# A change to a kernel

A Trainium2 kernel in raw Bass. Each change is traced through the code before it is run; then its result is given, and at the end why.

## The inputs

From the reference program:

~~~python
D_MODEL = 1024
BATCH = 1
SEQ = 256
DEPTH = 2
HEAD_DIM = 64
N_HEADS = D_MODEL // HEAD_DIM
N_HEADS_A = N_HEADS // 2
N_KV_A = N_HEADS_A // 4
N_HEADS_B = N_HEADS - N_HEADS_A
D_FF = 4 * D_MODEL
GRID_W = 64
AXIAL_THETA = 10000.0
ROPE_THETA = 500000.0
ROPE_DIM = HEAD_DIM // 4
BLOCK_Q = 128
DILATED_PATTERNS = ((128, 1), (512, 4), (2048, 16))
NORM_EPS = 1e-6
NEG_INF = -1e30
QA_W = N_HEADS_A * HEAD_DIM
KVA_W = N_KV_A * HEAD_DIM
QB_W = N_HEADS_B * HEAD_DIM
IN_W = QA_W + 2 * KVA_W + 3 * QB_W
MIX_W = QA_W + QB_W
D_MIX = D_MODEL
A_HEADS = (3 * D_MIX) // (8 * HEAD_DIM)
A_WIDTH = A_HEADS * HEAD_DIM
IDX_HEADS = 4
IDX_DIM = HEAD_DIM
DSA_TOPK_MAX = 256
B_HEADS = D_MIX // (4 * HEAD_DIM)
B_QK_DIM = HEAD_DIM // 2
B_WIDTH = B_HEADS * HEAD_DIM
SUBLN_EPS = 1e-5
C_HEADS = A_HEADS
C_WIDTH = C_HEADS * HEAD_DIM
MOBA_BLOCK = 256
MOBA_TOPK = 3
ROPE_FRACTION = 4
MAX_POS_OFFSET = 1024
Q_BLOCK = 128
MOBA_Q_BLOCK = 32
D_FF_2 = 2816
N_EXPERTS = 8
TOP_K_EXPERTS = 2
def setup_inputs(seed=0):
    out = dict(first_inputs(seed))
    for name, value in second_inputs(seed + 1).items():
        if name != "x":
            out[name + "_2"] = value
    return out
def setup_inputs(seed=0):
    import zlib
    import numpy as np
    out = dict(_drawn_inputs(seed))
    spreads = {}
    factors = {'q_norm': 4.516,
     'k_norm': 4.526,
     'out_norm_a': 2.868,
     'out_norm_b': 3.338,
     'diff_lambda_2': 8.0,
     'diff_subln_2': 8.0,
     'b_ada_2': 2.916,
     'g_attn_2': 8.0,
     'g_ffn_2': 7.713,
     'g_final_2': 5.496}
    for name, (base, spread) in spreads.items():
        noise = np.random.default_rng([zlib.crc32(name.encode()), seed]).standard_normal(out[name].shape)
        drawn = base * np.exp(spread * noise) if base else spread * noise
        out[name] = __import__('jax').numpy.asarray(drawn.astype(out[name].dtype))
    for name, factor in factors.items():
        out[name] = (out[name] * factor).astype(out[name].dtype)
    return out
~~~

## The kernel

This version passes the check below. Parts that the changes do not touch are left out, as marked.

~~~python
from contextlib import ExitStack
import itertools
import numpy as np
import concourse.bass as bass
from concourse import mybir
F32 = mybir.dt.float32
F32R = mybir.dt.float32r
I32 = mybir.dt.int32
ALU = mybir.AluOpType
ACT = mybir.ActivationFunctionType
AX = mybir.AxisListType
P = 128
# ... lines 13 to 15 left out
KC = D // P
DEPTH = 2
HD = 64
HA, KVA, HB = 8, 2, 8
# ... lines 20 to 52 left out
PIECE = 2048
# ... lines 54 to 60 left out
for _name, _w in (("ident", P), ("ones", P), ("before", P), ("iota", P), ("dilated", TT * SEQ), ("causal", TT * SEQ),
# ... lines 62 to 78 left out
def constants():
# ... lines 80 to 86 left out
    put("ident", np.eye(P))
# ... lines 88 to 156 left out
def build(nc, A, out):
    ctx = ExitStack()
    with ctx:
# ... lines 160 to 200 left out
        ident, ones, before, iota = k_("ident"), k_("ones"), k_("before"), k_("iota")
# ... lines 202 to 221 left out
        bank = [ctx.enter_context(nc.psum_tensor(f"bank{i}", [P, COL], F32)) for i in range(8)]
# ... lines 223 to 236 left out
        tp_done, tpe_done, hh_done, hl_done = sem("tp_done"), sem("tpe_done"), sem("hh_done"), sem("hl_done")
# ... lines 238 to 282 left out
        MOE = 2 * DEPTH - 1
# ... lines 284 to 294 left out
        POOLED = {TILE0[l] + k for l in LAYERS for k in range(tiles_in(l) + len(OUT_TILES))
                  if k not in (range(6) if l == 0 else BY_DVE1 if l < DEPTH else BY_DVE2)} | {FF0[l] + k for l in LAYERS if l < MOE for k in range(2)}
# ... lines 297 to 356 left out
        ATT2_BANKS, FF2_BANKS = (6, 7, 2, 3), (2, 3, 4, 5)
# ... lines 358 to 370 left out
        def turned_at(k, banks):
            j = k % (KC // 2)
            return bank[(LOW_BANKS, banks)[k // (KC // 2)][j // 2]][:, (j % 2) * SEQ:(j % 2 + 1) * SEQ]
# ... lines 374 to 440 left out
        def gate_mul(dve, at, ntt, src, dst, banks):
            for t in range(ntt):
                dve.wait_ge(act_done, at + t + 1)
                dve.tensor_tensor(scr(dst + t * F_GATED, F_GATED), scr(src + t * F_GATED, F_GATED),
                                  banks[t][:, F_GATED:2 * F_GATED], ALU.mult).then_inc(sq_done, 1)
# ... lines 446 to 454 left out
        def _(sp):
# ... lines 456 to 472 left out
            def tile(parts):
                prev = ring.before_raw()
                t, s, _, _ = ring.next()
# ... lines 476 to 503 left out
            def ada_piece(l, k, n):
                to = scr(X_ADA + n * PIECE, PIECE)
# ... lines 506 to 509 left out
                sp.dma_start(to.unsqueeze(1), src[:, bass.ds(k, 1), n * PIECE:(n + 1) * PIECE]).then_inc(ada_in[n], 16)
# ... lines 511 to 517 left out
            for l in LAYERS:
# ... lines 519 to 558 left out
                elif l < MOE:
# ... lines 560 to 623 left out
        def _(pool):
# ... lines 625 to 662 left out
            def gain_tables(l):
# ... lines 664 to 668 left out
                for i in range(2):
                    g = qkg[:, l, i, :]
                    pool.tensor_tensor(g_tables[:, 2 * i], cos, g.unsqueeze(1).broadcast_to([P, TT, HD]), ALU.mult)
                    for t in range(TT):
                        gb = g.rearrange("p (b d) -> p b d", b=2)
                        sb_ = sin[:, t, :].rearrange("p (b d) -> p b d", b=2)
                        to = g_tables[:, 2 * i + 1, t].rearrange("p (b d) -> p b d", b=2)
                        for o, w in ((0, 16), (16, 0)):
                            ins = pool.tensor_tensor(to[:, :, o:o + 16], sb_[:, :, o:o + 16], gb[:, :, w:w + 16], ALU.mult)
                ins.then_inc(tab_done, 1)
            pool.wait_ge(half_d, 1)
            for l in LAYERS:
# ... lines 681 to 694 left out
                else:
# ... lines 696 to 703 left out
                    if l == MOE:
                        pool.wait_ge(av_done, UNIT0[l] + UNITS[l])
                        pool.memset(big[:, 0:TT * D], 0.0).then_inc(acc_zero, 1)
                    if l < MOE:
# ... lines 708 to 768 left out
        def _(dve):
# ... lines 770 to 779 left out
            def lo(n=TILE):
                t, s, q, _ = ring.next()
                dve.wait_ge(hi_done, t + 1)
                dve.tensor_tensor(w_lo[:, q, 0:n], raw(s)[:, 0:n], w_hi[:, q, 0:n].bitcast(F32), ALU.subtract).then_inc(lo_dve, 1)
            def pool_tiles(n):
                for _ in range(n):
                    ring.next()
            def norm(to=None):
# ... lines 788 to 795 left out
                for t in range(TT):
                    roots[0] += 1
                    dve.wait_ge(rstd_done, roots[0])
                    if to is None:
                        dve.tensor_scalar(h[:, t, :], x[:, t, :], stat[:, 2, t:t + 1], None, ALU.mult).then_inc(xn_done, 1)
                    else:
                        dve.scalar_tensor_tensor(to[:, t, :], x[:, t, :], stat[:, 2, t:t + 1], rowg[:, :], ALU.mult, ALU.mult
                                                 ).then_inc(xn_done, 1)
            sums, roots, turned, xns, updates, parted = [0], [0], [0], [0], [0], [0]
            def turn(gain, shift, banks):
# ... lines 806 to 810 left out
                for k in range(KC):
                    dve.wait_ge(tp_done, KC * m + k - k % 2 + 2)
                    src = bank[banks[k // 2]][:, (k % 2) * SEQ:(k % 2 + 1) * SEQ]
# ... lines 814 to 817 left out
            def low(b, gain, slot, banks):
                dve.wait_ge(hh_done, splits_before(turned[0]) + b + 1)
                for k in (2 * b, 2 * b + 1):
                    ins = dve.scalar_tensor_tensor(hT_lo[:, slot(k), :], turned_at(k, banks), gain(k),
# ... lines 822 to 835 left out
            def cross(add, gain, slot, banks, between=None):
# ... lines 837 to 839 left out
                low(0, gain, slot, banks)
                low(1, gain, slot, banks)
# ... lines 842 to 844 left out
                low(2, gain, slot, banks)
                low(3, gain, slot, banks)
# ... lines 847 to 906 left out
            def tables():
# ... lines 908 to 950 left out
                link(dve.tensor_tensor(own, ident, iota, ALU.mult))
# ... lines 952 to 978 left out
            for l in LAYERS:
# ... lines 980 to 997 left out
                elif l >= DEPTH:
                    turn(gated_gain(m, 0), shift_of(m, 0), ATT2_BANKS)
# ... lines 1000 to 1007 left out
                def masked_max(u):
                    for s in range(2):
# ... lines 1010 to 1015 left out
                        for t in range(TT):
                            to = sp_set(s, u)[:, t]
                            src = bank[SC[j % 3]][:, t * SEQ:(t + 1) * SEQ]
                            least = att[:, 1, j, t:t + 1]
                            if l < DEPTH and u >= B1:
                                a = 2 * (u - B1) + s
                                dve.tensor_scalar(to, src, nrq[:, a, t:t + 1], -TAKEN, ALU.mult, ALU.min, accum_out=least
                                                  ).then_inc(mx_done, 1)
                            else:
# ... lines 1025 to 1030 left out
                                dve.tensor_tensor_reduce(to, src, mask[:, t], -SCALE32 if is_diff(l, u) else -SCALE, -TAKEN,
# ... lines 1032 to 1062 left out
                if l < DEPTH:
# ... lines 1064 to 1098 left out
                    def key_rows():
# ... lines 1100 to 1107 left out
                        to = h[:, :, 0:2 * P].rearrange("p t (i d n) -> p t i d n", i=KVA, d=2)
                        for d in range(2):
                            ins = dve.tensor_tensor(to[:, :, :, d, :], v, r.broadcast_to([P, TT, KVA, HD]), ALU.mult)
# ... lines 1111 to 1120 left out
                    def scaled(c, t, o, banks):
                        at = x[:, t, c * COL:(c + 1) * COL]
                        return dve.scalar_tensor_tensor(at, bank[banks[c][t]][:, :], stat[:, 2, o + t:o + t + 1], at,
# ... lines 1124 to 1157 left out
                else:
# ... lines 1159 to 1264 left out
                    cross_gated(add_last, l < MOE)
                if l >= DEPTH:
                    ring.stage(3 if l < MOE else MORE_RAW, 3, 1)
                ring.mark()
                if l < MOE:
# ... lines 1270 to 1272 left out
                if l >= DEPTH:
                    turn(gated_gain(m, 1), shift_of(m, 2), FF2_BANKS)
# ... lines 1275 to 1315 left out
                elif l < MOE:
# ... lines 1317 to 1357 left out
                if l < MOE:
# ... lines 1359 to 1385 left out
                link(dve.tensor_tensor(equal, equal, k_("earlier", NE, NE).unsqueeze(1).broadcast_to([P, TT, NE, NE]), ALU.mult))
# ... lines 1387 to 1428 left out
                def experts(t0, loads0, n0):
                    def body(i, p, n, first, last):
                        expert_ring(ring, i, p, t0, loads0)
                        def step(j, more=True, ahead=0):
# ... lines 1433 to 1437 left out
                            for _ in range(ahead):
# ... lines 1439 to 1446 left out
                            for _ in range(late):
# ... lines 1448 to 1542 left out
        def _(act):
# ... lines 1544 to 1580 left out
            def high(b, gain, slot, banks):
                act.wait_ge(tp_done, KC * turned[0] + 2 * b + 2)
                for k in (2 * b, 2 * b + 1):
                    ins = act.activation(hT_hi[:, slot(k), :], turned_at(k, banks), ACT.Copy, scale=gcol[:, gain + k:gain + k + 1])
                ins.then_inc(hh_done, 1)
            def cross(gain, slot, banks):
                square_half(0)
                high(0, gain, slot, banks)
                high(1, gain, slot, banks)
                square_half(1)
                updates[0] += PARTS
                high(2, gain, slot, banks)
                high(3, gain, slot, banks)
# ... lines 1594 to 1604 left out
            def ada_columns(l):
                act.wait_ge(mods_out, 16 * (l + 1))
                with nc.allow_non_contiguous_dma(reason="columns of the modulation"):
                    for a, v in enumerate((0, 3)):
                        to = modcol[:, l, 2 * KC * a:2 * KC * (a + 1)]
                        act.dma_start(to.unsqueeze(2), mod_columns(l, v).unsqueeze(2)).then_inc(mods_in[l], 16)
# ... lines 1611 to 1619 left out
            for l in LAYERS:
# ... lines 1621 to 1647 left out
                def empty(c, n, banks, used):
# ... lines 1649 to 1651 left out
                    for t in range(TT):
                        by = stat[:, 2, t:t + 1] if l < DEPTH else 1.0
                        act.activation(prj[:, t, c:c + n], bank[banks[t]][:, 0:n], ACT.Copy, scale=by).then_inc(pge_done, 1)
                def square_rows(rows, n, banks):
                    for t in range(TT):
                        act.activation(rows[:, t], bank[banks[t]][:, 0:n], ACT.Square, scale=stat[:, 2, t:t + 1]
# ... lines 1658 to 1679 left out
                def y_high(u):
                    k, half_ = y_chunk(l, u), bank[OB][:, (u % 2) * SEQ:(u % 2 + 1) * SEQ]
                    act.wait_ge(av_done, U0 + u + 1)
                    if l < DEPTH:
                        act.activation(y_square(u), half_, ACT.Square).then_inc(ysq_done, 1)
                        to = hid_hi if u < B1 else hT_hi
                        act.activation(to[:, k % 4, :], half_, ACT.Copy, scale=gcol[:, G_OUT + KC * m + k:G_OUT + KC * m + k + 1]
# ... lines 1687 to 1724 left out
                else:
# ... lines 1726 to 1773 left out
                    ring.stage(3 if l < MOE else MORE_RAW, 3, 1)
                    loads0 = list(ring.loads)
                    hi()
                    if l == MOE:
# ... lines 1778 to 1783 left out
                else:
                    square_halves()
                    if l < MOE:
# ... lines 1787 to 1825 left out
                elif l < MOE:
# ... lines 1827 to 1846 left out
                else:
# ... lines 1848 to 1865 left out
                    def output(p, n, used):
                        act.wait_ge(w_used, FREE_SPLIT + used)
                        act.wait_ge(ix_made, 2 * n + 2)
                        act.wait_ge(scattered, 16 * (n + 1))
                        for c in range(2):
                            act.activation(y_out[:, c * COL:(c + 1) * COL], bank[2 + c][:, :], ACT.Copy, scale=listw[:, p:p + 1]
                                           ).then_inc(yo_done, 1)
                    def experts(t0, loads0, n0):
                        def body(i, p, n, first, last):
                            expert_ring(ring, i, p, t0, loads0)
                            te = t0 + i * (2 * MT) + MT * p
                            def step(j, up, more=True, ahead=0):
                                w, late = (F_GATED, 3) if narrow(j) else (F_WIDE, 4)
                                if isinstance(j, int) and j == MS - 1:
                                    late = 2 if more else 1
                                late -= ahead
                                for _ in range(ahead):
                                    hi()
                                act.wait_ge(w_used, FREE_SPLIT + up)
                                act.activation(scr(X_MACT, w), bank[1 if narrow(j) else 0][:, 0:w], ACT.Silu).then_inc(act_done, 1)
                                hi()
                                if more:
                                    hi()
                                hid_high_part(ub + n * MS + j, 0, w // P, bank[0], None if more else LISTED_SPARE)
                                for _ in range(late):
                                    hi()
                            step(0, te + (2 if first else 0), ahead=int(first))
                            if not first:
                                output(1 - p, n - 1, te + 2)
                            step(1, te + 6, ahead=1)
                            if last:
                                last_listed(n0 // NE)
                            expert_steps(act, ring, lambda j: step(j, te + 6 * j - 1, not (last and isinstance(j, int))),
                                         lambda: None if last else listed_rows(1 - p, n + 1))
                        listed_rows(0, n0)
                        each_expert(act, n0, body)
                    def last_output(turn_):
                        if turn_:
                            act.wait_ge(st_done, turn_)
                        for c in range(2):
                            o = slice(c * COL, (c + 1) * COL)
                            act.wait_ge(yr_done, 2 * turn_ + c + 1)
                            act.activation(ye_hi[:, o], y_scaled[:, o], ACT.Copy).then_inc(ye_done, 1)
                    def finish(turn_):
                        xu = UPDATED + PARTS * turn_
                        for c in range(2):
                            o = slice(c * COL, (c + 1) * COL)
                            for t in range(TT):
                                at = PART_SUM + TT * c + t
                                act.wait_ge(xu_done, xu + 2 * c + t + 1)
                                act.activation(squared[:, t, o], x[:, t, o], ACT.Square, accum_out=stat[:, 0, at:at + 1]
                                               ).then_inc(ss_done, 1)
                        act.wait_ge(xg_done, PARTS)
                        act.wait_ge(rstd_done, ROOT_LAST)
                        for c in range(2):
                            o = slice(c * COL, (c + 1) * COL)
                            act.activation(h[:, 1, o], h[:, 1, o], ACT.Copy, scale=stat[:, 2, 1:2]).then_inc(last_done, 1)
                        for c in range(2):
                            o = slice(c * COL, (c + 1) * COL)
                            act.wait_ge(last_done, c + 1)
                            act.dma_start(out[0, P:TT * P, o], h[:, 1, o]).then_inc(out_done, 16)
                    experts(t0, loads0, 0)
                    act.wait_ge(flag_done, 1)
                    full = act.value_load(flag[0:1, 0:1], min_val=0, max_val=SEQ + 1)
                    with act.If(full < P + 2):
                        last_output(0)
                        finish(0)
                    with act.If(full > P + 1):
                        last_output(0)
                        t1, loads1 = expert_after(t0, loads0)
                        ring.t, ring.i, ring.loads = t1, 0, list(loads1)
                        hi()
                        hi()
                        experts(t1, loads1, NE)
                        last_output(1)
                        finish(1)
        @block.tensor
        def _(pe):
            ring = Tiles(POOLED)
            def product(dst, a_hi, a_lo, b_hi, b_lo, start, stop_):
# ... lines 1946 to 1954 stand in the diff
                        ins = pe.transpose(bank[banks[k // 2]][:, o:o + P], h[:, t, k * P:(k + 1) * P], ident)
                        if t == TT - 1:
                            ins.then_inc(tp_done, 1)
                turned[0] += 1
            xns, turned = [0], [0]
            def turn_half(c, banks):
                for t in range(TT):
                    if turned[0]:
                        pe.wait_ge(xu_done, PARTS * (turned[0] - 1) + TT * c + (TT if c and banks == PT else t + 1))
                    else:
                        pe.wait_ge(x_in, 16)
                    for k in range(KC // 2 * c, KC // 2 * (c + 1)):
                        ins = pe.transpose(turned_at(k, banks)[:, t * P:(t + 1) * P], x[:, t, k * P:(k + 1) * P], ident)
                        if t == TT - 1:
                            ins.then_inc(tp_done, 1)
                turned[0] += c
            def rows_split(k):
                if k % 2 == 0:
                    pe.wait_ge(hl_done, splits_before(turned[0] - 1) + k // 2 + 1)
            def lhs(k, t):
                s = slice(t * P, (t + 1) * P)
                return hT_hi[:, k, s], hT_lo[:, k, s]
            def lhs_mlp(k, t):
                return lhs(mlp_slot(k), t)
            def lhs_listed(k, t):
                s = slice((k % 2) * P, (k % 2 + 1) * P)
                return hT_hi[:, k // 2, s], hT_lo[:, k // 2, s]
            def next_low():
                t_, _, q, _ = ring.next()
                if ring.by_pool(t_):
                    pe.wait_ge(lo_pool, ring.ranked(t_) + 1)
                else:
                    pe.wait_ge(lo_dve, FREE_RAW + ring.ranked(t_) + 1)
                return q
            def rows_of(dst, left, n, k0, nk, first, last, ntt=TT, ready=None, free=None):
                q = next_low()
                for k in range(nk):
                    s = slice(k * n, (k + 1) * n)
                    if ready:
                        ready(k0 + k)
                    for t in range(ntt):
                        if free and k == 0:
                            free(t)
                        ins = product(dst[t][:, 0:n], *left(k0 + k, t), w_hi[:, q, s], w_lo[:, q, s],
                                      first and k == 0, last and k == nk - 1)
                ins.then_inc(w_used, 1)
            def up(dst, left, ntt, n, ready=None):
                for a in range(2):
                    rows_of(dst, left, n, 4 * a, 4, a == 0, a == 1, ntt, ready)
            def rows_one(k):
                pe.wait_ge(hl_done, splits_before(turned[0] - 1) + k + 1)
            def down(at, nd, ntt, dst, first, last, halfway=None):
                pe.wait_ge(hidl_done, at + ntt)
                for b in range(nd):
                    q = next_low()
                    for i in range(2):
                        f = 2 * b + i
                        if halfway and f == nd:
                            halfway()
                        for t in range(ntt):
                            o = slice(t * P, (t + 1) * P)
                            for c in range(2):
                                s = slice(i * D + c * COL, i * D + (c + 1) * COL)
                                ins = product(dst(t, c), hid_hi[:, f, o], hid_lo[:, f, o], w_hi[:, q, s], w_lo[:, q, s],
                                              first and f == 0, last and f == 2 * nd - 1)
                    ins.then_inc(w_used, 1)
            def down_last(at, nd, between):
                pe.wait_ge(hidl_done, at + TT)
                q = [next_low() for _ in range(nd)]
                for c in range(2):
                    for t in range(TT):
                        o = slice(t * P, (t + 1) * P)
                        for f in range(2 * nd):
                            s = slice(f % 2 * D + c * COL, f % 2 * D + (c + 1) * COL)
                            f_hi, f_lo = hidden(f, ROWS_SPARE)
                            ins = product(bank[(FA, PT)[c][t]][:, :], f_hi[:, o], f_lo[:, o], w_hi[:, q[f // 2], s],
                                          w_lo[:, q[f // 2], s], False, f == 2 * nd - 1)
                        if c and t:
                            ins.then_inc(w_used, nd)
                        else:
                            ins.then_inc(part_done, 1)
                        if c and not t:
                            between()
            def turn_hidden(at, ntt, n, src, width_, dst):
                for t in range(ntt):
                    pe.wait_ge(sq_done, at + t + 1)
                    for f in range(n):
                        ins = pe.transpose(dst[t][:, f * P:(f + 1) * P],
                                           scr(src + t * width_ + f * P, P), ident)
                    ins.then_inc(ht_done, 1)
            pe.wait_ge(c_in, 16)
            ub = 0
            for l in LAYERS:
                m = l % DEPTH
                U0, NU, T0, Q0 = UNIT0[l], UNITS[l], TILE0[l], TURN0[l]
                evacuated = PGE0[l]
                if l == 0:
                    turn_half(0, ATT_BANKS)
# ... lines 2053 to 2062 stand in the diff
                    c, n, k0, nk = in_tiles(l)[i]
                    rows_of(banks_of(to), lhs, n, k0, nk, k0 == 0, k0 + nk == KC,
                            ready=(rows_split if l < DEPTH else rows_one) if waits_rows else None)
                def turn_heads(b):
                    to = (TURN_BANK1 if l < DEPTH else TURN_BANK2)[b]
                    for i, (where, c) in enumerate(turn_of(l, b)):
                        for t in range(TT):
                            src = prj[:, t, c:c + P] if where == "prj" else h[:, t, c:c + P]
                            o = i * SEQ + t * P
                            ins = pe.transpose(bank[to][:, o:o + P], src, ident)
                    ins.then_inc(qt_done, 1)
                def chunks_in(n):
                    pe.wait_ge(qte_done, Q0 + n)
                def scores(u):
                    if u:
                        pe.wait_ge(mx_done, 4 * (U0 + u - 1) + 2)
                    q, k = chunks(l, u)
                    for t in range(TT):
                        for s, (base, dims) in enumerate(bases(l, u)):
                            r = slice(base, base + dims)
                            ins = pe.matmul(bank[SC[(2 * u + s) % 3]][:, t * SEQ:(t + 1) * SEQ], qkT[r, q, t * P:(t + 1) * P],
                                            qkT[r, k, :], start=True, stop=True)
                            if t == TT - 1:
                                ins.then_inc(sc_done, 1)
                def turn_scores(u):
                    n0 = 4 * (U0 + u)
                    for s in range(1 if is_diff(l, u) else 2):
                        if s == 0:
                            pe.wait_ge(nrm_done, n0 + (4 if is_diff(l, u) else 2))
                            pe.wait_ge(pta_done, U0 + u)
                        else:
                            pe.wait_ge(nrm_done, n0 + 4)
                            pe.wait_ge(ptb_done, pairs_before(l, u))
                        for k in range(TT):
                            for t in range(TT):
                                o = k * SEQ + t * P
                                ins = pe.transpose(bank[PT[s]][:, o:o + P], sp_set(s, u)[:, t, k * P:(k + 1) * P], ident)
                        ins.then_inc(ptb_t if s else pta_t, 1)
                def values(u):
                    pe.wait_ge(pta_done, U0 + u + 1)
                    vc = v_columns(l, u)
                    if is_diff(l, u):
                        for t in range(TT):
                            for k in range(TT):
                                ins = pe.matmul(bank[OB][:, t * SEQ + HD * u:t * SEQ + HD * (u + 1)],
                                                pt_set(0)[:, k * SEQ + t * P:k * SEQ + (t + 1) * P], prj[:, k, vc[0]:vc[0] + HD],
                                                start=k == 0, stop=k == TT - 1)
                    else:
                        n = pairs_before(l, u)
                        pe.wait_ge(ptb_done, n + 1)
                        if n > PAIR0[l]:
                            pe.wait_ge(yl_done, n)
                        elif l >= DEPTH:
                            pe.wait_ge(yd_copied, m + 1)
                        for k in range(TT):
                            for s in range(2):
                                ins = pe.matmul(bank[OB][HD * s:HD * (s + 1), (u % 2) * SEQ:(u % 2 + 1) * SEQ],
                                                prj[:, k, vc[s]:vc[s] + HD], pt_set(s)[:, k * SEQ:(k + 1) * SEQ],
                                                start=k == 0, stop=k == TT - 1)
                    ins.then_inc(av_done, 1)
                def squares_sum(u0, to):
                    pe.wait_ge(ysq_done, PAIR0[l] + u0 + 4)
                    pe.wait_ge(masks_in, 16)
                    for t in range(TT):
                        for i in range(4):
                            ins = pe.matmul(bank[to][:, t:t + 1], y_square(u0 + i)[:, t * P:(t + 1) * P], ones[:, 0:1],
                                            start=i == 0, stop=i == 3)
                    ins.then_inc(ys_done, 1)
                def out_tile(i, to, first, last):
                    a = OUT_TILES[i][1]
                    def left(k, t):
                        if l < DEPTH and a:
                            s = slice(t * P, (t + 1) * P)
                            return hid_hi[:, k - 4, s], hid_lo[:, k - 4, s]
                        return lhs(k, t)
                    rows_of(banks_of(to), left, COL, 4 * a, 4, first, last)
                def out_last(to, between, first):
                    q = next_low()
                    for t in range(TT):
                        for k in range(4):
                            s = slice(k * COL, (k + 1) * COL)
                            ins = product(bank[to[t]][:, :], *lhs(k, t), w_hi[:, q, s], w_lo[:, q, s], first and k == 0, k == 3)
# ... lines 2145 to 2195 left out
                            pe.wait_ge(mx_done, 4 * (U0 + NU))
                            out_tile(1, SC, True, True)
                    squares_sum(B1, SC[2])
                    pe.wait_ge(yl_done, PAIR0[l] + NU)
                    pe.wait_ge(xp_done, 2 * TT * l + TT)
                    out_tile(2, FA, True, True)
                    pe.wait_ge(xp_done, 2 * TT * l + 2 * TT)
                    out_last(PT, lambda: turn_half(0, MLP_BANKS), True)
                else:
                    pe.wait_ge(rope_i_done, m + 1)
                    turn_heads(0)
                    turn_heads(1)
                    in_tile(4, FA)
                    for i in range(I2):
                        chunks_in(2)
                        s = slice(HD * (i % 2), HD * (i % 2) + HD)
                        for t in range(TT):
                            ins = pe.matmul(bank[IX_BANKS[i]][:, t * SEQ:(t + 1) * SEQ], qkT[s, i // 2, t * P:(t + 1) * P],
                                            qkT[s, 2, :], start=True, stop=True)
                        ins.then_inc(ix_done, 1)
                    pe.wait_ge(rope_b_done, l + 1)
                    turn_heads(2)
                    turn_heads(3)
                    pe.wait_ge(pge_done, evacuated + 3 * TT)
                    in_tile(5, FA)
                    chunks_in(4)
                    for n in range(NU + 2):
                        if n < 3:
                            pe.wait_ge(ixe_done, I2 * m + min(n + 2, I2))
                        if n == ND:
                            chunks_in(7)
                        if n < NU:
                            scores(n)
                        if n == 3:
                            pe.wait_ge(rope_c_done, m + 1)
                            pe.wait_ge(pge_done, evacuated + 6 * TT)
                            turn_heads(4)
                            turn_heads(5)
                        if n == 4:
                            pe.wait_ge(rope_a_done, m + 1)
                            turn_heads(7)
                            turn_heads(8)
                        if 0 <= n - 1 < NU:
                            turn_scores(n - 1)
                        if n == 3:
                            chunks_in(5)
                            turn_heads(6)
                        if n >= 2:
                            if n == ND + 2:
                                pe.wait_ge(pge_done, evacuated + 7 * TT)
                            values(n - 2)
                        if n == 0:
                            in_tile(6, FA)
                        if n == 1:
                            pe.wait_ge(pge_done, evacuated + 4 * TT)
                            in_tile(7, FA)
                            in_tile(8, FA)
                        if n == 2:
                            pe.wait_ge(pge_done, evacuated + 5 * TT)
                            in_tile(9, FA)
                            in_tile(10, FA)
                        if n == 4:
                            chunks_in(TURNS2)
                            in_tile(11, FA)
                        if n == 5:
                            in_tile(12, FA)
                        if n == 7:
                            pe.wait_ge(yd_normed, TT * (m + 1))
                            for c in range(2):
                                for t in range(TT):
                                    o = c * SEQ + t * P
                                    ins = pe.transpose(bank[FA[0]][:, o:o + P], yd[:, t, c * P:(c + 1) * P], ident)
                            ins.then_inc(yd_t, 1)
                        if n == 9:
                            pe.wait_ge(ydl_done, m + 1)
                            pe.wait_ge(yl_done, PAIR0[l] + C2 // 2)
                            out_tile(0, FA, True, False)
                    pe.wait_ge(mx_done, 4 * (U0 + NU))
                    out_tile(1, PT, True, False)
                    pe.wait_ge(yl_done, PAIR0[l] + NU - ND)
# ... lines 2276 to 2282 stand in the diff
                if l < MOE:
                    nd = 2 if l < DEPTH else 1
                    nf, wid = (4, F_UP) if l < DEPTH else (2, F_GATED)
                    a2 = X_ACT2
                    def mlp_rows(k):
                        if k == 0:
                            pe.wait_ge(hl_done, splits_before(turned[0]) + 1)
                        else:
                            if k == 2:
                                turn_half(1, MLP_BANKS)
                            rows_split(k)
                    def sums_at(t, c):
                        return bank[(FA, PT)[c][t]][:, :]
                    left = lhs_mlp if l < DEPTH else lhs
                    rows_to = [bank[0], bank[1]]
                    def turn_step(j):
                        turn_hidden(ub + TT * j, TT, nf, a2, wid, [bank[2], bank[3]])
                    def step(j):
                        up(rows_to, left, TT, COL)
                        down(ub + TT * (j - 1), nd, TT, sums_at, False, False)
                        turn_step(j)
                    def read_by_act(t):
                        pe.wait_ge(act_done, ub + t + 1)
                    up(rows_to, left, TT, COL, mlp_rows if l < DEPTH else rows_one)
                    if l < DEPTH:
                        rows_of(rows_to, left, COL, 0, 4, True, False, free=read_by_act)
                        turn_step(0)
                        rows_of(rows_to, left, COL, 4, 4, False, True)
                    else:
                        turn_step(0)
                        up(rows_to, left, TT, COL)
                    down(ub, nd, TT, sums_at, True, False)
                    turn_step(1)
                    with pe.Fori(0, J - 3) as j:
                        ring.enter(j, 2 + nd)
                        step(j + 2)
                    ring.leave(J - 3)
                    up(rows_to, left, TT, COL)
                    down(ub + TT * (J - 2), nd, TT, sums_at, False, False, lambda: turn_step(J - 1))
                    down_last(ub + TT * (J - 1), nd, lambda: turn_half(0, ATT_BANKS) if l < DEPTH - 1 else None)
                    ub += TT * J
                    if l < DEPTH:
                        pe.wait_ge(ada_used, NPIECE * KC * (l + 1))
                        pe.wait_ge(act_done, ub)
                        for r in range(NROW):
                            ins = pe.matmul(bank[0][0:NROW, :], row_of[:, NROW - 1 - r:2 * NROW - 1 - r],
                                            big[:, r * COL:(r + 1) * COL], start=r == 0, stop=r == NROW - 1)
                        ins.then_inc(ada_t, 1)
                    if l == DEPTH:
                        ring.stage()
                    continue
                for k in range(KC):
                    rows_one(k)
                    ins = product(bank[6][0:NE, 0:SEQ], wr_hi[:, k, :], wr_lo[:, k, :], hT_hi[:, k, :], hT_lo[:, k, :],
                                  k == 0, k == KC - 1)
                ins.then_inc(lgt_done, 1)
                for t in range(TT):
                    for k in range(KC):
                        ins = pe.transpose(bank[2 * t + k // 4][:, (k % 4) * P:(k % 4 + 1) * P], htf[:, k, t * P:(t + 1) * P], ident)
                ins.then_inc(hr_t, 1)
                pe.wait_ge(lge_done, 1)
                for t in range(TT):
                    ins = pe.transpose(bank[4][:, t * NE:(t + 1) * NE], lgT[:, t * P:(t + 1) * P], ident[0:NE, 0:NE])
                ins.then_inc(lg_done, 1)
                pe.wait_ge(sel_done, 2)
                sel = rt[:, 5]
                pe.matmul(bank[5][:, 0:NE], before, sel[:, 0, :], start=True, stop=True)
                pe.matmul(bank[5][:, NE:2 * NE], ones, sel[:, 0, :], start=True, stop=False)
                pe.matmul(bank[5][:, NE:2 * NE], before, sel[:, 1, :], start=False, stop=True)
                pe.matmul(bank[5][:, 2 * NE:3 * NE], ones, sel[:, 0, :], start=True, stop=False)
                pe.matmul(bank[5][:, 2 * NE:3 * NE], ones, sel[:, 1, :], start=False, stop=True).then_inc(cnt_done, 1)
                def gather(n):
                    pe.wait_ge(g_done, 3 * n + 3)
                    for k in range(KC):
                        for t in range(TT):
                            ins = pe.matmul(bank[4 + k // 4][:, (k % 4) * P:(k % 4 + 1) * P], h[:, t, k * P:(k + 1) * P],
                                            scr(X_G + t * P, P), start=t == 0, stop=t == TT - 1)
                    ins.then_inc(ga_done, 1)
                def list_places(n):
                    pe.wait_ge(g_done, 3 * n + 3)
# ... lines 2363 to 2367 left out
                def turn_fetched(n, n0):
                    pe.wait_ge(rows_in, 16 * (n - n0 // NE))
                    for k in range(KC):
                        ins = pe.transpose(bank[4 + k // 4][:, (k % 4) * P:(k % 4 + 1) * P], fetched[:, k * P:(k + 1) * P], ident)
                    ins.then_inc(ga_done, 1)
                def turn_last_list(n):
                    pe.wait_ge(last_g, TT * (n // NE) + TT)
                    pe.wait_ge(ix_made, 2 * n + 2)
                    for t in range(TT):
                        ins = pe.transpose(bank[6][:, t * P:(t + 1) * P], scr(X_G + t * P, P), ident)
                    ins.then_inc(gt_t, 1)
                def last_sums(n):
                    pe.wait_ge(hidl_done, ub + n * MS + MS)
                    q = [next_low() for _ in range(2)]
# ... lines 2382 to 2474 left out
~~~

## The check

Each version is built for the chip and then run in the instruction-level simulator with its race detector on. The run must end, and the outputs must be finite and agree with the reference within bounds. A version can fail by a data race, a semaphore race, a deadlock, NaN or inf, wrong values, a read of memory that it has not written, or a refusal by the build. The simulator fills memory that was never written with NaN and refuses most reads of bytes that still belong to an earlier tile.

## Change 1, to the kernel above

~~~diff
--- before.py
+++ after.py
@@ -1946,9 +1946,13 @@
                 pe.matmul(dst, a_hi, b_hi, start=start, stop=False)
                 pe.matmul(dst, a_hi, b_lo, start=False, stop=False)
                 return pe.matmul(dst, a_lo, b_hi, start=False, stop=stop_)
-            def turn_rows(banks):
+            def spin(n, to):
+                for _ in range(n):
+                    pe.transpose(bank[to][:, 0:P], ident, ident)
+            def turn_rows(banks, idle=(0, 0)):
                 for t in range(TT):
                     xns[0] += 1
+                    spin(idle[t], 0)
                     pe.wait_ge(xn_done, xns[0])
                     for k in range(KC):
                         o = (k % 2) * SEQ + t * P
@@ -2053,10 +2057,12 @@
                     turn_half(1, ATT_BANKS)
                     pe.wait_ge(r_in, 16 * R_LOADS)
                     pe.transpose(bank[1][:, 0:NG], slab[0:NG, S_RAW:S_RAW + P], ident[0:NG, 0:NG]).then_inc(gc_t, 1)
+                    spin(18, 0)
                 elif l < DEPTH:
                     turn_half(1, ATT_BANKS)
                 else:
-                    turn_rows(ATT2_BANKS)
+                    turn_rows(ATT2_BANKS, (32, 4) if l > DEPTH else (0, 0))
+                    spin(8 if l > DEPTH else 0, 0)
                 def banks_of(two):
                     return [bank[b] for b in two[:TT]]
                 def in_tile(i, to, waits_rows=False):
@@ -2276,7 +2282,8 @@
                     out_tile(2, FA, False, True)
                     out_last(PT, lambda: None, False)
                 if l >= DEPTH:
-                    turn_rows(FF2_BANKS)
+                    turn_rows(FF2_BANKS, (28 if l < MOE else 16, 6))
+                    spin(5, 0)
                     ring.stage(3 if l < MOE else MORE_RAW, 3, 1)
                 ring.mark()
                 J = steps(l)
~~~

### Trace

**1. The hunks in order.**
- Hunk 1 adds `spin(n, to)`: n PE transposes of `ident` into `bank[to][:, 0:P]`, with no wait and no increment. `turn_rows` gains `idle` and calls `spin(idle[t], 0)` before its `xn_done` wait.
- Hunk 2 adds `spin(18, 0)` at l=0 after the `gc_t` transpose. For l=3 it adds idle (32, 4) and `spin(8, 0)`. For l=2 every count is 0.
- Hunk 3 gives idle (28, 6) at l=2 and (16, 6) at l=3 before the feed-forward, then `spin(5, 0)` in both.

The only memory newly written is bank 0, columns 0 to 127. The only memory newly read is `ident`. No semaphore count changes.

**2. Operand legality and source.** `pe.transpose(bank[to][:, 0:P], ident, ident)` writes 128 fp32 columns, 512 bytes of a 2 KiB bank. The input is SBUF, the output is PSUM, and the identity is the one that the existing transposes use. `bank` tiles are `[P, COL]` F32. `ident` is loaded before `pe.wait_ge(c_in, 16)`, which stands ahead of `for l in LAYERS`, and every spin call is inside that loop. No unwritten byte is read. DVE also reads `ident` in `own, ident, iota`, but two reads do not conflict.

**3. Map of the banks.** The gated and wide MLP fixes the sets. `rows_to = [bank[0], bank[1]]`, `turn_hidden` targets `[bank[2], bank[3]]`, and the sums stay open in `bank[(FA, PT)[c][t]]` for the whole loop. Four live accumulators beside banks 0 to 3 must be banks 4 to 7, so FA and PT together are 4 to 7. The assignments of SC and OB are in left-out lines; bank 0 may be one of them, so both cases are tested below.

**4. l=0, `spin(18, 0)`.** Does it overwrite a row turned by `turn_half`, which ACT and DVE still have to read? The halves go to LOW_BANKS and ATT_BANKS, both defined out of sight. LOW_BANKS can be inferred: at l<2, `up(rows_to, ..., mlp_rows)` starts writing bank 0 after only the first `hl_done`, while chunks 2 and 3 of the low half are still to be read. Bank 0 therefore cannot carry them, and chunks 0 and 1 lie in the other bank of the pair. Their low part is only known read after that same `hl_done`, so this alone does not exclude bank 0 from holding chunks 0 and 1.

**5. Tightening step 4.** At the end of l=0 the code runs `down_last(..., lambda: turn_half(0, ATT_BANKS))` and then a matmul into `bank[0][0:NROW, :]`. The waits before that matmul are `ada_used` and `act_done` at `ub`. Neither names the reads of the freshly turned half 0. If LOW_BANKS held bank 0, this matmul would destroy chunks 0 and 1. Likewise l=1 opens with `turn_half(1, ATT_BANKS)` guarded only by `xu_done`, with no printed wait for the reader of the modulation in bank 0. With ATT_BANKS holding bank 0, the modulation would be lost. Both pairs therefore avoid bank 0. The `gc_t` result is in bank 1, which the spin does not touch, and a different bank does not collide. No earlier use of bank 0 at l=0 is printed; the left-out start of DVE and ACT cannot be checked for PSUM use.

**6. l=2 attention start.** Bank 0 still carries the modulation of l=1, `row_of` times `big`, ending in `ada_t`. Would a spin overwrite it? `(32, 4) if l > DEPTH else (0, 0)` with l=2 and DEPTH=2 gives (0, 0), and `spin(8 if l > DEPTH else 0, 0)` gives 0. Nothing is written, and the dangerous trip is skipped.

**7. l=3 attention start, 32 spins before any wait.** The last users of bank 0 are from l=2. The last `up(rows_to, ...)` fills banks 0 and 1. ACT reads them for Silu and increments `act_done`. DVE's `gate_mul` waits for `act_done` at + t + 1, reads `banks[t][:, F_GATED:2 * F_GATED]` and increments `sq_done`. PE then calls `down(..., lambda: turn_step(J - 1))`. With nd=1 the loop has f=0, 1, and `f == nd` is met at f=1, so the lambda runs. `turn_hidden` waits `sq_done >= ub + TT*(J-1) + 1` and then + 2, so both reads of bank 0 are complete before `down_last`. No modulation is made there, since `if l < DEPTH` is false. The spins follow in PE order. PE cannot pass bank 0 to anyone before they finish, because the matmuls start and complete in program order.

**8. The same place, second row.** `turn_rows` t=0 writes banks 6, 7, 2, 3. ACT or DVE may start on them only after `tp_done`, which is raised at t=1. The four spins, and the eight after, are in bank 0, which ATT2_BANKS = (6, 7, 2, 3) excludes. A transpose clears the `has_written` bits of its own bank only, and no group is open in bank 0. Later `in_tile` calls start theirs with `k0 == 0`.

**9. l=2 and l=3 before the feed-forward.** Is bank 0 still being read when 28 or 16 spins begin?
- If it is a score bank, `pe.wait_ge(mx_done, 4 * (U0 + NU))` before `out_tile(1, PT, ...)` covers every `masked_max`: 2 heads by 2 row tiles per unit.
- If it is OB, `pe.wait_ge(yl_done, PAIR0[l] + NU - ND)` covers all pairs, and the diff units' copy was waited for at the first pair by `yd_copied`. That the low part follows the ACT high copy rests on left-out lines, though a low part has to subtract the high one.
- If it was an IX bank, `ixe_done` was waited for at n<3.
- If it was a turn bank, `chunks_in(TURNS2)` covers it.

The residual update reads FA and PT, banks 4 to 7, which the spins do not touch.

**10. After those spins.** At l=2 `up(rows_to, ...)` starts bank 0 with start set, overwriting the identity. At l=3 the logits go to bank 6, and `htf` transposes overwrite all of bank 0, k=0 to 3 at t=0, before `hr_t`. FF2_BANKS = (2, 3, 4, 5) excludes bank 0. The rows in those banks are intact, and no reader sees the identity data.

**11. Semaphores and progress.** `tp_done`, `xn_done` and `gc_t` keep their numbers. Spins wait for nothing, so no cycle can arise, and delayed PE work only makes others wait longer.

**12. Weighing.** No fault was found. The riskiest access is the run of 32 unguarded writes to bank 0 at l=3, closed by the `sq_done` wait in `turn_hidden`. Next is the pre-feed-forward run, closed by `mx_done` and `yl_done`. The remaining doubt is an unseen reader of bank 0 at l=0 or during attention. The forecast is that the version passes.

Verdict before the run: it passes the check (chance of passing: 91 in 100).

### Result

The version passed the check. It also gave the right result on a Trainium2 chip.

## Why change 1 passed

A near version failed with a data race:

~~~text
PsumBankConflict: PSUM bank conflict (core 0): Activation READ(bank2) and the earlier PE WRITE(bank2) both use PSUM bank 2, partitions 0-31, and nothing orders them: the earlier instruction is PE instruction #38 and engine Activation is only synchronized with PE instructions through #17.
Prior Instruction I-8656 :  PE Matmult out=[dt.float32@bank2_set:[[512, 128], [1, 128]]] in=[dt.float32@const_set:[[1932, 128], [1, 128]], dt.float32@const_set:[[1932, 128], [1, 128]]] start_tensor_calc=True stop_tensor_calc=True is_transpose=True tile_size=(128, 128) tile_position=(0, 0) 
[cut]
~~~

From that version to this one:

~~~diff
--- before.py
+++ after.py
@@ -2058,10 +2058,10 @@
                     pe.wait_ge(r_in, 16 * R_LOADS)
                     pe.transpose(bank[1][:, 0:NG], slab[0:NG, S_RAW:S_RAW + P], ident[0:NG, 0:NG]).then_inc(gc_t, 1)
-                    spin(24, 2)
+                    spin(18, 0)
                 elif l < DEPTH:
                     turn_half(1, ATT_BANKS)
                 else:
                     turn_rows(ATT2_BANKS, (32, 4) if l > DEPTH else (0, 0))
-                    spin(10, 0)
+                    spin(8 if l > DEPTH else 0, 0)
                 def banks_of(two):
                     return [bank[b] for b in two[:TT]]
~~~

The riskiest places are spins into a bank that another engine still reads. At l=0 nothing orders `spin(18, 0)` against ACT; it holds only because ACT is not reading bank 0 then. The near version had `spin(24, 2)` there, and its message shows a PE `is_transpose=True` write to bank 2 with both inputs from the same constant, PE #38. It conflicts with an Activation read of bank 2, synchronized only through #17. Two `turn_half` calls give 8 + 8 transposes and the `gc_t` transpose makes 17, so, if only these are counted, #38 is a spin. The spin increments nothing that ACT waits on. The read is likely `high` or another read of the turned rows; the message does not name it.

The second edit gates `spin(8 if l > DEPTH else 0, 0)`. At l=2, bank 0 holds the l=1 modulation closed by `ada_t`, and the only printed PE wait between that matmul and the spin, `xn_done` in `turn_rows`, is not shown to order its reader. What the old `spin(10, 0)` alone would do was not run.

At l=3 the `sq_done` waits in `turn_hidden` order the earlier reads of bank 0. The deciding rule is the message's and the PSUM skill page's: two engines on one bank and quadrant need an order, whatever columns they touch.

The trace in hindsight. The forecast was right. Steps 5 to 7 decided it: bank 0 kept clear of the turned halves, counts of 0 at l=2, and `sq_done` at l=3. Step 4 excludes bank 0 for chunks 2 and 3 only and says so; step 5 carries the argument for chunks 0 and 1 and for ATT_BANKS. Steps 4, 5 and 9 rested on left-out bank tables and waits. The pass settles, for the simulator, the doubt about an unseen reader of bank 0 at l=0 and during attention, and the chip run gave the right result.

To carry over. When dummy PE transposes are added to fill idle time, list for each call and each layer which engine may still be reading the target PSUM bank, and find the PE wait that orders it; an unused column range of the bank is not enough.
